# A change to a kernel

A Trainium2 kernel in raw Bass. Each change is traced through the code before it is run; then its result is given, and at the end why.

## The inputs

From the reference program:

~~~python
D_MODEL = 2048
BATCH = 1
SEQ = 256
DEPTH = 1
GRID_W = 64
CTX_LEN = 256
D_MIX = D_MODEL
D_ATTN = D_MIX // 2
D_RWKV = D_MIX - D_ATTN
HEAD_DIM = 64
N_HEADS_A = D_ATTN // HEAD_DIM
N_KV_HEADS = 4
GQA_GROUP = N_HEADS_A // N_KV_HEADS
WINDOW = 128
BLOCK = 128
BAND = BLOCK + 2 * WINDOW
ROPE_BASE = 10000.0
RWKV_HEAD = 64
N_HEADS_R = D_RWKV // RWKV_HEAD
D_DECAY_LORA = max(32, int(round(1.8 * D_RWKV ** 0.5 / 32)) * 32)
D_AAA_LORA = max(32, int(round(1.8 * D_RWKV ** 0.5 / 32)) * 32)
D_GATE_LORA = max(32, int(round(0.6 * D_RWKV ** 0.8 / 32)) * 32)
D_FF = -(-(8 * D_MODEL) // (3 * 256)) * 256
NORM_EPS = 1e-6
LNX_EPS = 64e-5
MASK_VALUE = -1e30
ATTN_SPLITS = (D_ATTN, N_KV_HEADS * HEAD_DIM, N_KV_HEADS * HEAD_DIM)
RWKV_SPLITS = (D_RWKV, D_RWKV, D_RWKV, D_DECAY_LORA, D_DECAY_LORA, D_AAA_LORA, D_AAA_LORA, D_GATE_LORA)
D_IN_ATTN = sum(ATTN_SPLITS)
D_IN_RWKV = sum(RWKV_SPLITS)
D_IN = D_IN_ATTN + D_IN_RWKV
F32 = jnp.float32
DEPTH_2 = 2
def setup_inputs(seed=0):
    out = dict(first_inputs(seed))
    for name, value in second_inputs(seed + 1).items():
        if name != "x":
            out[name + "_2"] = value
    return out
def setup_inputs(seed=0):
    import zlib
    import numpy as np
    out = dict(_drawn_inputs(seed))
    spreads = {}
    factors = {'attn_sink': 8.0,
     'k_a': 4.019,
     'lnx_g': 7.203,
     'lnx_b': 8.0,
     'norm_b_2': 8.0,
     'mem_norm_g_2': 8.0,
     'kv_norm_g_2': 8.0,
     'final_norm_g_2': 2.727}
    for name, (base, spread) in spreads.items():
        noise = np.random.default_rng([zlib.crc32(name.encode()), seed]).standard_normal(out[name].shape)
        drawn = base * np.exp(spread * noise) if base else spread * noise
        out[name] = jnp.asarray(drawn.astype(out[name].dtype))
    for name, factor in factors.items():
        out[name] = (out[name] * factor).astype(out[name].dtype)
    return out
~~~

## The kernel

This version passes the check below. Parts that the changes do not touch are left out, as marked.

~~~python
import itertools
from collections import Counter
from contextlib import ExitStack
import numpy as np
import concourse.bass as bass
from concourse import mybir
F32 = mybir.dt.float32
F32R = mybir.dt.float32r
ALU = mybir.AluOpType
ACT = mybir.ActivationFunctionType
AX = mybir.AxisListType
MUL, ADD, SUB, MAX = ALU.mult, ALU.add, ALU.subtract, ALU.max
T = 256
# ... lines 14 to 18 left out
SEMAPHORES = (
    [f"raw{i}" for i in range(NRAW)]
    + ["hi", "lo_v", "lo_g", "mm", "ada_mm", "ada_v"]
    + [f"ld_mem{i}" for i in range(4)] + ["ld_const", "ld_c", "ld_c2", "ld_ctx", "ld_x", "ld_attn", "ld_rwkv", "ld_gup", "ld_x2", "ld_ret", "ld_x3", "ld_dil"]
# ... lines 23 to 25 left out
    + ["silu_s", "silu_v", "part_s", "ada_end", "mod_v"]
# ... lines 27 to 32 left out
    + ["out_mm", "out_s", "out_v", "sp_hi", "sp_lo_v", "sp_lo_g"]
    + ["glu_s", "glu_v", "glu_hi", "glu_lo", "res_v", "fin_v"]
    + ["mh_mm", "mh_s", "mh_v", "rh_mm", "rh_s", "rh_v", "rh_g", "dh_mm", "dh_s", "dh_v"]
)
# ... lines 37 to 44 stand in the diff
BESIDE_FFN = (1, 0)
LATE = 41
# ... lines 47 to 53 stand in the diff
    def add(name, nts, kgs=range(4)):
        names.extend((name, nt, kg) for nt in nts for kg in kgs)
    for kg, before in enumerate(BESIDE_NORM):
        names += [*itertools.islice(modulation, before), ("w_k", 0, kg)]
    for name, nts, beside in BESIDE:
        for w in [(name, nt, kg) for nt in nts for kg in range(4)]:
            names += [w, *itertools.islice(modulation, beside)]
# ... lines 61 to 66 left out
    def in_turns(name_a, a, name_b, b):
        names.extend(t for kg in range(4) for t in ((name_a, a, kg), (name_b, b, kg)))
# ... lines 69 to 95 left out
    for j, (name, nt, kg) in enumerate(names):
# ... lines 97 to 153 left out
class Program:
    own_sem = None
    end_sem = None
    def __init__(self, mem, io, out, sems, table, e=None):
        self.A, self.io, self.out, self.sems, self.table = mem.__getitem__, io, out, sems, table
# ... lines 159 to 163 left out
    def sig(self, name, key, by=1):
        self.count[name] += by
        if self.live:
            assert self.table[name, key] == self.count[name], (name, key)
        else:
            assert (name, key) not in self.table, (name, key)
            self.table[name, key] = self.count[name]
        return self.sems[name]
    def wait_ge(self, name, key):
        if not self.live:
            return
        v = self.table[name, key]
        if v > self.seen.get(name, 0):
            self.seen[name] = v
            self.e.wait_ge(self.sems[name], v)
    def own(self):
        return self.sig(self.own_sem, self.count[self.own_sem])
    def wait_own(self):
        if self.count[self.own_sem]:
            self.wait_ge(self.own_sem, self.count[self.own_sem] - 1)
# ... lines 184 to 200 left out
    def cst(self, name, n):
        o = COLS[name]
        return self.cs[:, o:o + n]
    def names(self):
        A = self.A
        self.cs = A("const")
        self.ident, self.ones, self.blk = self.cst("ident", 128), self.cst("ones", 128), self.cst("blk", 128)
        self.tm = [A("tm")[:, i, :] for i in range(4)]
        self.rst = [A("rst")[:, i, :] for i in range(2)]
        self.xt, self.mix, self.mod, self.sc, self.sc16 = A("x"), A("mix"), A("mod"), A("sc"), A("sc16")
        self.gs, self.cols, self.phc = A("gs"), A("cols"), A("phc")
        self.acts = {"HA": (A("hah"), A("hal")), "HB": (A("hbh"), A("hbl"))}
# ... lines 213 to 215 left out
        self.ready, self.freed, self.big_freed, self.tok = {}, {}, {}, {}
        self.m32 = A("hal32").rearrange("p (c n) -> p c n", c=16)
        wk = A("work")
        self.work4 = [wk[:, 1024 * i:1024 * i + 1024].rearrange("p (c n) -> p c n", c=4) for i in range(7)]
# ... lines 220 to 226 stand in the diff
        self.wdad = wk[:, 6144:7168].rearrange("p (c n) -> p c n", c=2)
        self.gd = wk[:, 7168:7680].rearrange("p (c n) -> p c n", c=2)
        self.kT, self.qT, self.rT = A("xk"), A("hb_q"), A("hb_r")
        self.ts, self.ts_rem = self.cst("ts", 56), A("tsr")
# ... lines 231 to 235 left out
        self.parts = [wk[:, 7168 + 256 * i:7424 + 256 * i] for i in range(2)]
        self.sink = self.cst("sink", 16)
        self.yT = self.mix[:, 8:16, :]
# ... lines 239 to 264 left out
    def schedule(self):
        self.begin()
        modulation, memory = self.ada_all(), self.memory_kv()
        rest(self.squares(0))
# ... lines 269 to 275 stand in the diff
        run_all((memory, 1), (limited(modulation, 16), 1), (self.normed(2, 2, "HA"), 1))
        self.token_shift_gains()
        both = [(fb, 0, "B", 128 * fb, "both", 0) for fb in range(2)]
# ... lines 279 to 281 left out
        begun = [limited(g, n) for before in BESIDE_NORM for g, n in ((modulation, before), (key_value[0], 1))]
# ... lines 283 to 287 left out
        run_all((chain(*key_value[:4]), 1), (limited(modulation, 24), 2))
        run_all((chain(*key_value[4:]), 1), (limited(modulation, 32), 2))
        rest(self.after(lora_and_kv[0], modulation, (2,)))
# ... lines 291 to 293 left out
        run_all((limited(dense, 4), 1), (limited(modulation, 8), 2))
# ... lines 295 to 304 left out
        self.sums = None
        outs = [self.gemm("w_out", n, range(4), xonly if n < 4 else self.halved("B", "HA"), "v" if n < 4 else "v2",
                          lambda j, n=n: self.ev_x(j, n, 2, 3)) for n in range(8)]
# ... lines 308 to 317 stand in the diff
                value = self.gemm("ffn3", j, range(4), self.halved("B", "HA"), "v", lambda g, j=j, k0=k0: self.swiglu(g, j, 2 * (j - 2 * k0)))
                if j:
                    rest(self.after(chain(gate, value), modulation, (0,) if part else BESIDE_FFN))
# ... lines 321 to 346 left out
    def after(self, g, other, counts):
        counts = itertools.cycle(counts)
        for _ in g:
            rest(limited(other, next(counts)))
# ... lines 351 to 357 stand in the diff
                    self.ada_tile(t)
                else:
                    self.next_tile("adaT", nt, kg)
                if before and kg == 0:
                    self.ada_part(*before)
                if before and kg == 2:
                    self.ada_sum(before[0])
                    before = None
                if kg == 3 and nt in BY_PE:
# ... lines 367 to 374 stand in the diff
    def squares(self, r):
        yield from range(6)
    def next_tile(self, name, nt, kg):
# ... lines 378 to 380 left out
        assert (t.name, t.nt, t.kg) == (name, nt, kg), (t.name, t.nt, t.kg, name, nt, kg)
        self.split_ahead(i)
        return t
    def split_ahead(self, i=None):
        for j in range(self.split, min((self.i if i is None else i) + AHEAD + 1, self.gate)):
            if TILES[j].kind != "raw":
                self.split_tile(TILES[j])
            elif TILES[j].name == "adaT":
# ... lines 389 to 391 left out
        pass
    def raw_of(self, t):
        return self.A("raw")[:, t.j % NRAW, 0:4 * t.w]
# ... lines 395 to 403 stand in the diff
        return 6 if R < 2 else 2 + R % 2 if R < 10 else 7
    def rope_out(self, R):
        at = T * (R % 2) if R >= 10 else 0
        return self.G(self.rope_bank(R))[:, at:at + T]
    def silu(self, again):
        pass
    def ada_tile(self, t):
        pass
    def ada_part(self, nt, last):
        pass
    def ada_sum(self, nt):
        pass
    def ada_rows(self, t):
        pass
    def gemm(self, name, nt, kgs, outs, frees, ev, w=256, kbase=0):
# ... lines 419 to 423 left out
        for b, at in enumerate(job.banks):
# ... lines 425 to 427 left out
        for at, kg in enumerate(kgs):
# ... lines 429 to 450 left out
    def dense(self):
# ... lines 452 to 465 left out
        outs = [(0, 256 * fb, "B", 32 * fb, "HA", 0) for fb in range(2)]
# ... lines 467 to 647 left out
        for tiles, after in groups:
# ... lines 649 to 657 left out
    def pipeline_tight(self, groups):
        before = None
        for tiles, after in groups:
# ... lines 661 to 669 left out
            before = after([m for m, _ in made])
# ... lines 671 to 721 left out
    def project(self, name, which, r, heads, beside):
        outs = [(0, 256 * fb, "B", 128 * fb, "wide", 0) for fb in range(2)]
# ... lines 724 to 748 left out
class Tensor(Program):
# ... lines 750 to 780 left out
    def ada_tile(self, t):
        raw = self.raw_of(t).rearrange("p (c n) -> p c n", c=4)
        nt = BY_PE[t.nt]
# ... lines 784 to 793 left out
    def ada_sum(self, nt):
        self.wait_ge("part_s", nt)
        part = self.part(nt)
        for fb in range(2):
            m = self.e.matmul(self.G(self.ada_bank(nt))[:, 256 + 2 * fb:258 + 2 * fb], part[:, 128 * fb:128 * fb + 128], self.cst("sel", 2),
                              start=True, stop=True, skip_group_check=True)
        m.then_inc(self.sig("ada_end", nt), 1)
# ... lines 801 to 1210 left out
        at = lambda m: self.ring[m % len(self.ring)]
# ... lines 1212 to 1244 left out
class Scalar(Program):
    own_sem, end_sem = "own_s", "end_s"
    def act(self, out, in_, func, **kw):
        return self.e.activation(out, in_, func, **kw)
    def begin(self):
        self.wait_ge("ld_const", 0)
        self.act(self.tm[0][:, 0:32], self.cst("c", 32), ACT.Tanh, scale=0.5).then_inc(self.sig("silu_s", 0), 1)
# ... lines 1252 to 1273 left out
    def normed(self, k, r, dst):
# ... lines 1275 to 1277 left out
        for c in range(16):
# ... lines 1279 to 1284 left out
            else:
                a = self.act(hi[:, c, :], tmp, ACT.Copy)
            a.then_inc(self.sig("n_hi", (k, c)), 1)
# ... lines 1288 to 1301 stand in the diff
        hi, lo = self.hi_lo(t)
        self.wait_ge(f"raw{t.j % NRAW}", t.j)
        if t.n >= NW:
# ... lines 1305 to 1307 left out
        self.act(hi, self.raw_of(t), ACT.Copy).then_inc(self.sig("hi", t.n), 1)
# ... lines 1309 to 1316 left out
    def ev_shift2(self, job, dst, c, f):
        self.wait_ge("mm", job.n)
        self.wait_ge("gain_v", "ts")
        for fb in range(2):
            self.act(dst[:, c + fb, :], self.G(job.banks[fb]), ACT.Copy,
                     scale=self.ts_rem[:, f + fb:f + fb + 1]).then_inc(self.sig("own_part", (job.key, fb)), 1)
    def rope_raw(self, R, bank, off, w, scale, key):
        if R >= 4:
            self.wait_ge("rope_v", (R - 4, "add"))
        self.act(self.tm[R % 4], self.G(bank)[:, off:off + w], ACT.Copy, scale=scale).then_inc(self.sig("ev_s", key), 1)
# ... lines 1327 to 1342 left out
    def ev_r(self, job, n):
        self.wait_ge("mm", job.n)
        self.wait_fence(self.hb_free)
        for fb in range(2):
            f = 2 * n + fb
            self.act(self.rT[:, f, :], self.G(job.banks[0])[:, 256 * fb:256 * fb + 256], ACT.Copy,
                     scale=self.ts_rem[:, f:f + 1]).then_inc(self.sig("own_part", (job.key, fb)), 1)
    def ev_gd(self, job):
        self.wait_ge("mm", job.n)
        self.wait_ge("ada_end", BY_PE[-1])
        for fb in range(2):
            self.act(self.gd[:, fb, :], self.G(job.banks[0])[:, 256 * fb:256 * fb + 256], ACT.Copy,
                     scale=self.ts_rem[:, 26 + fb:27 + fb]).then_inc(self.sig("own_part", (job.key, fb)), 1)
        for fb in range(2):
            self.wait_ge("ev_v", (job.key, fb - 1))
            self.act(self.gd[:, fb, :], self.gd[:, fb, :], ACT.Tanh, scale=0.5).then_inc(self.sig("own_part", (job.key, "t", fb)), 1)
    def attn(self):
# ... lines 1360 to 1366 left out
        def soft(j):
            c, p, k = j // 2, self.pbuf[j % 2], 8 * (j % 8)
            self.wait_ge("at_v", (j, "nm"))
            for half in range(2):
                self.act(p[:, half, :], p[:, half, :], ACT.Exp, bias=self.cols[:, k + 2 + half:k + 3 + half],
                         accum_out=self.cols[:, k + 4 + half:k + 5 + half]).then_inc(self.sig("at_s", (j, half, "e")), 1)
# ... lines 1373 to 1381 left out
        def result(j):
            c, qb = divmod(j, 2)
            if qb:
                self.wait_ge("at_mm", (j, "o"))
                self.act(self.mix[:, c, :], self.X(3)[:, 0:256], ACT.Copy).then_inc(self.sig("at_s", (c, "out")), 1)
# ... lines 1387 to 1403 left out
    def rwkv_load(self):
        self.wait_ge("mod_v", LATE - 1)
        self.e.dma_start(self.A("aup"), self.io["a_up"]).then_inc(self.sig("ld_rwkv", 0, 16), 16)
# ... lines 1407 to 1409 left out
        for i, (dst, name) in enumerate((("rwc", "rwkv_c"), ("wup", "w_up"), ("w0r", "w0"))):
            self.e.dma_start(self.A(dst), self.io[name]).then_inc(self.sig("ld_rwkv", i + 1, 16), 16)
    def rwkv_lora(self):
        self.wait_ge("ev_v", (("w_wa", 0, 0), 1))
        self.wait_ge("mod_v", LATE - 1)
        f, b = (self.wdad[h].rearrange("p l (o n) -> p l o n", o=2) for h in HALF)
        to_f, to_b = (self.A("lora")[h].rearrange("p l (o n) -> p l o n", o=2) for h in HALF)
        self.act(to_f[:, 0], f[:, 0], ACT.Tanh).then_inc(self.sig("kk_s", "lora0"), 1)
        self.act(to_b[:, 0], b[:, 0, :, ::-1], ACT.Tanh).then_inc(self.sig("kk_s", "lora1"), 1)
# ... lines 1419 to 1422 left out
    def key_norms(self):
        self.wait_fence(self.hb_free)
        for c in range(8):
            if c >= 2:
                self.wait_ge("kk_mm", c - 2)
            self.act(self.A("sq2")[:, c % 2, :], self.kT[:, c, :], ACT.Square, scale=self.cst("k_k", 8)[:, c:c + 1]).then_inc(self.sig("kk_s", ("sq", c)), 1)
# ... lines 1429 to 1435 left out
    def key_scales(self):
        inverse = self.A("inv")
        self.wait_ge("mm", self.used["HA"])
        for c in range(8):
            self.wait_ge("kk_v", "rc")
            self.act(self.A("sq")[:, c, :].rearrange("p (b h n) -> p b h n", b=4, h=2),
                     inverse[:, :, c, :].unsqueeze(3).to_broadcast([128, 4, 2, 64]), ACT.Copy).then_inc(self.sig("kk_s", ("wide", c)), 1)
            yield
    def bonus_begin(self):
        self.wait_ge("pre_mm", (7, "lw"))
        self.wait_ge("pre_v", (7, "lw1"))
        self.e.dma_start(self.A("gup"), self.io["g_up"][0:128, :]).then_inc(self.sig("ld_gup", 0, 16), 16)
        self.e.dma_start(self.A("gup2")[96:128, :], self.io["g_up"][128:160, :]).then_inc(self.sig("ld_gup", 1, 16), 16)
# ... lines 1449 to 1451 left out
    def bonus_a(self, c, k):
# ... lines 1453 to 1455 left out
        for d in range(2):
            at = 32 + 8 * d + c
            self.act(self.th[:, c % 2, d, :], self.ps[:, k + d, 0:256], ACT.Tanh, bias=self.cols[:, at:at + 1],
                     scale=0.5).then_inc(self.sig("out_s", (c, "th" if d else "th0")), 1)
    def bonus_k(self, c):
        rk = self.rk[:, c % 4, :]
        self.wait_ge("out_v", (c, "rk0"))
        self.act(rk, rk, ACT.Identity, scale=self.cols[:, 16 + c:17 + c], bias=self.cols[:, 24 + c:25 + c]).then_inc(self.sig("out_s", (c, "rk1")), 1)
# ... lines 1464 to 1471 left out
    def pre_lw(self, n, k):
        lw = self.A("lw")
        self.wait_ge("pre_v", (n, "lw1"))
        self.act(lw, lw, ACT.Tanh, scale=0.5).then_inc(self.sig("pre_s", (n, "lw0")), 1)
        self.wait_ge("pre_s", (n, "lw0"))
        self.act(lw, lw, ACT.Identity, scale=-0.5 * DECAY, bias=self.A("hk")[:, 16:17]).then_inc(self.sig("pre_s", (n, "lw")), 1)
    def pre_ab(self, n, k):
# ... lines 1479 to 1483 left out
        self.act(t, t, ACT.Tanh, scale=0.5).then_inc(self.sig("pre_s", (n, "t")), 1)
    def pre_decay(self, n, k):
# ... lines 1486 to 1489 left out
        self.act(self.joint["Pinv"], L, ACT.Exp, scale=-1.0).then_inc(self.sig("pre_s", (n, "Pinv")), 1)
# ... lines 1491 to 1535 left out
    def split_mix(self, key, dst, c, n, src):
# ... lines 1537 to 1540 left out
        else:
# ... lines 1542 to 1544 left out
            if key[1] >= 4:
                self.wait_ge("mh_v", (7 if b else 3, "mix"))
            elif b:
                self.wait_ge("dh_v", (4 * key[1] + 3, "mix"))
            else:
                self.wait_ge("rh_g", 2 * key[1] + 1)
        self.act(self.acts[dst][0][:, c:c + n, :], self.mix[:, src:src + n, :], ACT.Copy).then_inc(self.sig("sp_hi", key), 1)
# ... lines 1552 to 1558 stand in the diff
        if n >= 3:
            self.wait_ge("sum_mm", (r, n - 3))
        self.wait_ge("ev_v", job.emptied)
        self.act(self.work4[4 + n % 3][:, 0:2, :], self.xt[:, 2 * n:2 * n + 2, :], ACT.Square).then_inc(self.sig("sq_s", (r, n)), 1)
    def root_of_sums(self, r):
        self.root(r)
    def glu_gate(self, job, j):
# ... lines 1566 to 1571 left out
        self.act(s[:, 0:2, :], s[:, 2:4, :], ACT.Tanh, scale=0.5).then_inc(self.sig("glu_s", (j, "th")), 1)
# ... lines 1573 to 1581 left out
    def begin_retention(self):
        self.wait_fence(self.f4)
        self.e.dma_start(self.phc[:, 0:512], self.io["ret_c"]).then_inc(self.sig("ld_ret", 0, 16), 16)
# ... lines 1585 to 1587 left out
    def recall_on(self, m, lay, n, i):
        self.ring_free(m)
        at = 8 * lay + n
        self.wait_ge(f"spill{at % 6}", at)
        self.e.dma_start(self.ring[m % len(self.ring)],
                         self.io["mem_keep"][lay, n].rearrange("p (c n) -> p c n", c=2)).then_inc(self.sig(f"recall{i}", m, 16), 16)
    def finish_on(self, kind, job, m):
        dst = self.ring[m % len(self.ring)]
        self.wait_ge("mm", job.n)
        if kind[:3] != "rot":
            self.ring_free(m)
            self.act(dst, self.low(job), ACT.Copy).then_inc(self.sig("ev_s", (job.key, "low")), 1)
            if kind == "gated":
                self.wait_ge("ev_v", (job.key, 0))
                self.act(dst, self.gate_sum, ACT.Tanh, scale=0.5).then_inc(self.sig("ev_s", (job.key, "th")), 1)
        else:
            for c in range(2):
                R = self.ropes + c
                if R >= 4:
                    self.wait_ge("rope_v", (R - 4, "add"))
                self.act(self.tm[R % 4], self.G(job.banks[c])[:, T:2 * T], ACT.Copy, scale=ROT_SCALE[kind]).then_inc(
                    self.sig("ev_s", (job.key, ("low", c))), 1)
    def mem_head(self, h, mk, mv, mq, mg, ch):
# ... lines 1611 to 1620 left out
        for qb in range(2):
            pq = p[:, 256 * qb:256 * qb + 256]
            self.act(pq, pq, ACT.Exp, bias=self.cols[:, k + 2 + qb:k + 3 + qb], scale=1.0 / 16,
                     accum_out=self.cols[:, k + 4 + qb:k + 5 + qb]).then_inc(self.sig("mh_s", (h, qb, "e")), 1)
# ... lines 1625 to 1629 left out
    def ret_head(self, h, mq, mk, mv, mg, c, last):
# ... lines 1631 to 1636 left out
        self.e.dma_start(self.dec[h % 2], self.io["decay"][h]).then_inc(self.sig(f"ld_dec{h % 2}", h, 16), 16)
# ... lines 1638 to 1644 left out
    def begin_dilated(self):
        self.wait_fence(self.f8)
        self.e.dma_start(self.io["x_keep"], self.xt).then_inc(self.sig("st_x", 0, 16), 16)
        self.e.dma_start(self.phc[:, 0:1152], self.io["dil_c"]).then_inc(self.sig("ld_dil", 0, 16), 16)
        self.wait_ge("st_x", 0)
    def dil_head(self, ms, c, h, last):
        for qb in range(2):
# ... lines 1652 to 1656 left out
            self.act(p, p, ACT.Exp, bias=self.cols[:, k + 1:k + 2], scale=128 ** -0.5,
                     accum_out=self.cols[:, k + 2:k + 3]).then_inc(self.sig("dh_s", (u, "e")), 1)
# ... lines 1659 to 1665 left out
    def reload_x2(self):
        self.wait_fence(self.f9)
        self.e.dma_start(self.xt, self.io["x_keep"]).then_inc(self.sig("ld_x3", 0, 16), 16)
class Vector(Program):
    own_sem, end_sem = "own_v", "end_v"
    def tt(self, out, a, b, op):
        return self.e.tensor_tensor(out, a, b, op)
    def stt(self, *a):
        return self.e.scalar_tensor_tensor(*a)
# ... lines 1675 to 1679 left out
    def begin(self):
        self.wait_ge("silu_s", 0)
        self.stt(self.sc, self.tm[0][:, 0:32], 1.0, self.cst("c", 32), ADD, MUL).then_inc(self.sig("silu_v", "a"), 1)
        self.wait_ge("silu_v", "a")
        self.ts1(self.sc, self.sc, 0.5, None, MUL).then_inc(self.sig("silu_v", "b"), 1)
        self.wait_ge("silu_v", "b")
        self.e.tensor_copy(self.sc16.rearrange("p (k n) -> p k n", n=16),
                           self.sc.unsqueeze(2).to_broadcast([128, 32, 16])).then_inc(self.sig("silu_v", "sc16"), 1)
# ... lines 1688 to 1701 left out
    def normed(self, k, r, dst):
# ... lines 1703 to 1705 left out
        if k == 3:
            self.wait_ge("mod_v", 39)
            self.stt(self.gs[:, 0:16], self.mods[:, 4, 0, :], 1.0, self.cst("norm2", 16), ADD, MUL).then_inc(self.sig("gain_v", "g2"), 1)
# ... lines 1709 to 1712 left out
        for c in range(16):
# ... lines 1714 to 1722 left out
            self.stt(tmp, src[:, c, :], gain[:, c:c + 1], self.rst[r % 2], MUL, MUL).then_inc(self.sig("n_tmp", (k, c)), 1)
# ... lines 1724 to 1728 left out
    def norm_lo(self, k, dst, c):
        tmp, hi, lo = self.norm_tm(k, c)[0], self.acts[dst][0][:, c, :].bitcast(F32), self.acts[dst][1][:, c, :]
        if k in SHIFTED:
            self.wait_ge("n_hi", (k, c))
            self.stt(lo, tmp, self.shift(k)[:, c:c + 1], hi, ADD, SUB).then_inc(self.sig("n_lo_v", (k, c)), 1)
        elif c % 2 == 0:
            self.wait_ge("n_hi", (k, c))
            self.tt(lo, tmp, hi, SUB).then_inc(self.sig("n_lo_v", (k, c)), 1)
    def wait_lo(self, k, c):
        self.wait_ge("n_lo_v" if k in SHIFTED or c % 2 == 0 else "n_lo_g", (k, c))
    def wait_x(self, c):
# ... lines 1740 to 1772 stand in the diff
        b = self.cst("ada_b", 96)[:, 2 * nt:2 * nt + 2].unsqueeze(2).to_broadcast([128, 2, 2])
        self.wait_ge("ada_end", nt)
        self.tt(dst, src, b, ADD).then_inc(self.sig("mod_v", nt), 1)
    def split_tile(self, t):
        if t.n % 2 == 0:
            hi, lo = self.hi_lo(t)
            self.wait_ge(f"raw{t.j % NRAW}", t.j)
            self.wait_ge("hi", t.n)
            self.tt(lo, self.raw_of(t), hi.bitcast(F32), SUB).then_inc(self.sig("lo_v", t.n), 1)
    def modulation(self):
        self.wait_ge("mod_v", 15)
        for t, at in ((0, 0), (1, 16)):
            self.stt(self.gs[:, at:at + 16], self.mods[:, 1, t, :], 1.0, self.cst("norm1", 16), ADD, MUL).then_inc(
# ... lines 1786 to 1794 left out
    def shifted(self, dst, src, f, nseq, key, between):
        d3, s3 = (v.rearrange("p (q n) -> p q n", q=nseq) for v in (dst, src))
        self.stt(d3[:, :, 1:T], s3[:, :, 0:T - 1], self.ts[:, f:f + 1], d3[:, :, 1:T], MUL, ADD).then_inc(self.sig("ev_v", between), 1)
        self.wait_ge("ev_v", between)
        self.stt(d3[:, :, 0:T - 1], s3[:, :, 1:T], self.ts[:, 28 + f:29 + f], d3[:, :, 0:T - 1], MUL, ADD).then_inc(self.sig("ev_v", key), 1)
# ... lines 1800 to 1803 left out
    def rope_rest(self, R, dst, sin):
        raw = self.tm[R % 4]
        self.wait_ge("rope_mm", R if R < 10 else R | 1)
        self.wait_ge("rope_g", R)
        self.tt(raw, self.rope_out(R), sin, MUL).then_inc(self.sig("rope_v", (R, "sin")), 1)
        self.wait_ge("rope_v", (R, "sin"))
        self.tt(dst, dst, raw, ADD).then_inc(self.sig("rope_v", (R, "add")), 1)
# ... lines 1811 to 1830 left out
    def attn(self):
        negative = self.gs[:, 16:32]
        def scores(j):
# ... lines 1834 to 1843 left out
            self.stt(nm, mx, -1.0, negative[:, 2 * c:2 * c + 2], MUL, ALU.min).then_inc(self.sig("at_v", (j, "nm")), 1)
# ... lines 1845 to 1871 left out
    def rwkv_begin(self):
        cols = self.cols
        self.wait_fence(self.f0)
        hk = self.A("hk")
        self.e.memset(self.PP[:, :, :, 0], 1.0).then_inc(self.own(), 1)
        self.e.memset(hk[:, 16:17], -0.5 * DECAY).then_inc(self.own(), 1)
        kac = self.cst("k_a", 8)
        self.ts1(cols[:, 16:24], kac, 0.5, None, MUL).then_inc(self.own(), 1)
        for d in range(2):
            self.ts1(hk[:, 8 * d:8 * d + 8], kac, 0.5, None, MUL).then_inc(self.own(), 1)
        self.ts1(cols[:, 24:32], kac, -1.0, 2.0, MUL, ADD).then_inc(self.own(), 1)
        self.ts1(cols[:, 32:48], self.cst("a0", 16), 0.5, None, MUL).then_inc(self.own(), 1)
# ... lines 1884 to 1892 left out
    def key_scales(self):
        for c in range(8):
            self.wait_ge("kk_mm", ("in", c))
            self.stt(self.A("kk")[:, c, :], self.kT[:, c, :], self.cst("k_k", 8)[:, c:c + 1], self.G(c % 2), MUL, MUL).then_inc(
# ... lines 1897 to 1916 left out
    def pre_ab(self, n, k):
# ... lines 1918 to 1920 left out
        self.tt(self.x16(self.joint["t"]), self.bank16(k), bcol(self.cst("a0", 16), 16, 64), ADD).then_inc(self.sig("pre_v", (n, "ab1")), 1)
    def pre_decay(self, n, k):
        t, u, kk, tk = self.joint["t"], self.joint["u"], self.A("kk"), self.tokens(n)
        self.wait_ge("pre_s", (n, "t"))
        for d in range(2):
            self.stt(u[:, d], t[:, d], 1.0, kk[:, :, tk[d]], ADD, MUL).then_inc(self.sig("pre_v", (n, f"u{d}")), 1)
    def pre_kd(self, n):
        t, t16, tk = self.joint["t"], self.x16(self.joint["t"]), self.tokens(n)
        self.wait_ge("pre_v", (n, "u1"))
        self.stt(t16, t16, -1.0, bcol(self.A("hk")[:, 0:16], 16, 64), ADD, MUL).then_inc(self.sig("pre_v", (n, "tb")), 1)
        self.wait_ge("pre_v", (n, "tb"))
        for d in range(2):
            self.stt(t[:, d], t[:, d], 1.0, self.kT[:, :, tk[d]], ADD, MUL).then_inc(self.sig("pre_v", (n, f"kd{d}")), 1)
# ... lines 1934 to 2057 left out
    def ev_x(self, job, n, gate, r):
# ... lines 2059 to 2062 left out
        if job.wide:
            parts = [(fb, self.G(job.banks[fb])[:, T * low:T * low + T], fb if low else ("high", fb)) for low in range(2) for fb in range(2)]
        else:
            parts = [(fb, self.G(job.banks[0])[:, T * fb:T * fb + T], fb - 1) for fb in range(2)]
# ... lines 2067 to 2100 left out
    def finish_on(self, kind, job, m):
        dst = self.ring[m % len(self.ring)]
# ... lines 2103 to 2105 left out
        elif kind == "gated":
# ... lines 2107 to 2113 left out
            self.stt(dst, dst, 1.0, g, ADD, MUL).then_inc(self.sig("ev_v", (job.key, "p")), 1)
# ... lines 2115 to 2117 left out
        else:
            for c in range(2):
                raw = self.tm[(self.ropes + c) % 4]
                self.wait_ge("ev_s", (job.key, ("low", c)))
                self.stt(raw, self.G(job.banks[c])[:, 0:T], ROT_SCALE[kind], raw, MUL, ADD).then_inc(self.sig("ev_v", (job.key, c)), 1)
# ... lines 2123 to 2125 left out
    def softmax_rows(self, name, of, acts, p, k, scale):
# ... lines 2127 to 2129 left out
        self.ts1(nm, mx, -scale, None, MUL).then_inc(self.sig(name, (*of, "nm")), 1)
# ... lines 2131 to 2134 left out
    def mem_head(self, h, mk, mv, mq, mg, ch):
# ... lines 2136 to 2155 left out
        self.tt(self.mix[:, ch:ch + 2, :], self.X(2).rearrange("p (c n) -> p c n", c=2), g, MUL).then_inc(self.sig("mh_v", (h, "mix")), 1)
        yield
    def ret_head(self, h, mq, mk, mv, mg, c, last):
# ... lines 2159 to 2174 left out
        self.tt(o, self.X(1).rearrange("p (c n) -> p c n", c=2), rr.unsqueeze(1).to_broadcast([128, 2, 256]), MUL).then_inc(
            self.sig("rh_v", (h, "o")), 1)
        yield
    def dil_head(self, ms, c, h, last):
# ... lines 2179 to 2197 left out
        self.tt(self.mix[:, h, :], self.X(ob)[:, 0:256], g[:, c, :], MUL).then_inc(self.sig("dh_v", (h, "mix")), 1)
        yield
class Gpsimd(Program):
    own_sem, end_sem = "own_g", "end_g"
    def tt(self, out, a, b, op):
        return self.e.tensor_tensor(out, a, b, op)
# ... lines 2204 to 2212 left out
    def split_tile(self, t):
        if t.n % 2:
            hi, lo = self.hi_lo(t)
            self.wait_ge(f"raw{t.j % NRAW}", t.j)
            self.wait_ge("hi", t.n)
            self.tt(lo, self.raw_of(t), hi.bitcast(F32), SUB).then_inc(self.sig("lo_g", t.n), 1)
    def ev_mem(self, job, m):
        self.wait_ge("ev_v", (job.key, 0))
        self.e.dma_start(self.io["mem_keep"][m // 8, m % 8], self.spill[m % 6]).then_inc(self.sig(f"spill{m % 6}", m, 16), 16)
    def rope_cos(self, R, raw, dst, cos):
        self.wait_ge(*raw)
# ... lines 2224 to 2234 left out
    def split_mix(self, key, dst, c, n, src):
        if not (key[0] in ("w_out_a", "w_out_b") and key[1] % 2 == 0):
            hi, lo = (v[:, c:c + n, :] for v in self.acts[dst])
            self.wait_ge("sp_hi", key)
            self.tt(lo, self.mix[:, src:src + n, :], hi.bitcast(F32), SUB).then_inc(self.sig("sp_lo_g", key), 1)
# ... lines 2240 to 2250 left out
        dst = self.ring[m % len(self.ring)]
# ... lines 2252 to 2262 left out
class Sync(Program):
    def schedule(self):
        A, io = self.A, self.io
        self.e.dma_start(self.cs[:, 0:NCONST], io["consts"]).then_inc(self.sig("ld_const", 0, 16), 16)
        for q in range(4):
            self.e.dma_start(self.m32[:, 4 * q:4 * q + 4, :], io["memT"][:, 4 * q:4 * q + 4, :]).then_inc(self.sig(f"ld_mem{q}", 0, 16), 16)
        quarters = {start + 4 * q: (dst, src, name, q) for start, dst, src, name in
                    ((20, self.mix[:, 0:16, :], "ctxT", "ld_ctx"), (52, self.xt, "xT", "ld_x")) for q in range(4)}
        for t in TILES:
# ... lines 2272 to 2280 stand in the diff
                for end in ("end_mm", "end_s", "end_v", "end_g"):
                    self.wait_ge(end, RWKV_DONE)
            if t.j >= NRAW:
                old = TILES[t.j - NRAW]
                if old.kind == "raw":
                    self.wait_ge("ada_mm" if old.name == "ada" else "ada_v", old.a)
# ... lines 2287 to 2289 left out
            src = io[t.name][t.nt, t.kg] if t.kind != "tail" else io[t.name][t.kg]
            self.e.dma_start(self.raw_of(t), src.rearrange("p c n -> p (c n)")).then_inc(self.sig(f"raw{t.j % NRAW}", t.j, 16), 16)
# ... lines 2292 to 2306 left out
def memory(nc, base):
    m = {}
    def at(name, off, shape, dt=F32):
        m[name] = nc.alloc_sbuf_tensor_at(name, [128, *shape], dt, offset=base + off)[:]
    K = 1024
# ... lines 2312 to 2314 left out
    x, hbh, hbl, hah, hal, mx = 56 * K, 72 * K, 88 * K, 104 * K, 120 * K, 136 * K
# ... lines 2316 to 2324 left out
    at("mod", c + 4128, [192])
# ... lines 2326 to 2328 left out
    at("cols", c + 5280, [64])
# ... lines 2330 to 2335 left out
    at("tm", c + 2048, [4, T])
    c += 6144
    at("work", c, [7680])
# ... lines 2339 to 2345 stand in the diff
    at("hb_r", hbh, [8, T])
    at("hb_q", hbh + 8192, [8, T])
    for i, n in enumerate(("X1", "BT1", "Xt1", "btok1", "ktok1", "AKA1", "ar1", "vtok1", "T1", "R", "U", "Z", "Pinv", "lw")):
        at(n, 4 * i * K, [1024])
    for i, n in enumerate(("t", "u", "ar0", "X0")):
        at(n, hal + 4 * i * K, [1024])
    for i, n in enumerate(("vtok0", "btok0")):
        at(n, hbh + 8 * K + 4 * i * K, [1024])
    for i, n in enumerate(("BT0", "Xt0", "ktok0", "AKA0")):
# ... lines 2355 to 2372 left out
def bass_program(nc, io, out):
    with ExitStack() as ctx:
# ... lines 2375 to 2379 left out
        for kind in (Sync, Tensor, Vector, Scalar, Gpsimd):
            kind(mem, io, out, sems, table).schedule()
        block = ctx.enter_context(nc.Block())
        block.sync(lambda e: Sync(mem, io, out, sems, table, e).schedule())
        block.tensor(lambda e: Tensor(mem, io, out, sems, table, e).schedule())
        block.vector(lambda e: Vector(mem, io, out, sems, table, e).schedule())
        block.scalar(lambda e: Scalar(mem, io, out, sems, table, e).schedule())
        block.gpsimd(lambda e: Gpsimd(mem, io, out, sems, table, e).schedule())
def tables():
# ... lines 2389 to 2419 left out
    parts = []
# ... lines 2421 to 2427 left out
    parts = [(i // (2 * n) == j // (2 * n)) & (i // n % 2 == 1) & (j // n % 2 == 0) for n in (1, 2, 4, 8, 16, 32)]
# ... lines 2429 to 2436 left out
def kernel(**inputs):
# ... lines 2438 to 2444 left out
    wo = np.concatenate([w_out[0:1024].reshape(16, 64, 2048)[heads].reshape(1024, 2048), w_out[1024:]], 0)
    tsc = []
    for n in ("ts_prev", "ts_next"):
        v = g[n][0]
        tsc.append(np.concatenate([columns(v[0:3328]), v[3328:3456][:, None], v[3360:3488][:, None]], 1))
    cc = np.stack([columns(g["c"][0]), columns(g["c_ctx"])], 2).reshape(128, 32)
    val = dict(sel=tab["sel"], ident=tab["ident"], ones=tab["ones"], blk=tab["blk"], rot32=tab["rot32"], rot128=tab["rot128"], c=cc,
               ada_b=columns(g["ada_b"][0]), norm1=columns(g["norm1_g"][0]), norm2=columns(g["norm2_g"][0]),
               final1=columns(g["final_norm_g"]), norm_a=columns(g["norm_a_2"][0]), norm_b=columns(g["norm_b_2"][0]),
               mem_g=columns(g["mem_norm_g_2"]), kv_g=columns(g["kv_norm_g_2"]), final2=columns(g["final_norm_g_2"]),
               ts=np.concatenate(tsc, 1), a0=np.concatenate([columns(g["a0"][0, d]) for d in range(2)], 1),
               k_k=columns(g["k_k"][0]), k_a=columns(g["k_a"][0]), r_k=columns(g["r_k"][0]), lnx_g=columns(g["lnx_g"][0]),
               lnx_b=columns(g["lnx_b"][0]), sink=np.broadcast_to(g["attn_sink"][0][heads][None, :], (128, 16)))
# ... lines 2458 to 2464 stand in the diff
        ada=tiled(np.concatenate([ada_w[:, 256 * nt:256 * nt + 256] for nt in BY_PE], 1)), adaT=ada_t, c_rows=c_rows, w_q=tiled(wq), w_ka=tiled(w_in[:, 1024:1280]), w_va=tiled(w_in[:, 1280:1536]),
        w_r=tiled(w_in[:, 1536:2560]), w_k=tiled(w_in[:, 2560:3584]), w_v=tiled(w_in[:, 3584:4608]),
        w_wa=tiled(w_in[:, 4608:4864]), w_gd=gd, w_out=tiled(wo), ffn1=tiled(g["ffn_w1"][0]), ffn3=tiled(g["ffn_w3"][0]),
# ... lines 2468 to 2470 left out
        a_up=g["a_up"][0].reshape(128, 1024), w0=np.repeat(g["w0"][0], 64, axis=0), g_up=g["g_up"][0], attn_c=tab["attn_c"], ret_c=tab["ret_c"],
        decay=tab["decay"], dil_c=tab["dil_c"], rwkv_c=tab["rwkv_c"])
    nc = _bacc.Bacc("TRN2", target_bir_lowering=False, num_devices=1)
    io, feed = {}, {}
    for name, a in arrays.items():
        a = np.ascontiguousarray(a)
        feed[f"in_{name}"] = a
        io[name] = nc.dram_tensor(f"in_{name}", a.shape, mybir.dt.from_np(a.dtype), kind="ExternalInput").ap()
    io["mem_keep"] = nc.dram_tensor("mem_keep", (2, 8, 128, 512), F32, kind="Internal").ap()
    io["x_keep"] = nc.dram_tensor("x_keep", (128, 16, T), F32, kind="Internal").ap()
# ... lines 2481 to 2485 left out
~~~

## The check

Each version is built for the chip and then run in the instruction-level simulator with its race detector on. The run must end, and the outputs must be finite and agree with the reference within bounds. A version can fail by a data race, a semaphore race, a deadlock, NaN or inf, wrong values, a read of memory that it has not written, or a refusal by the build. The simulator fills memory that was never written with NaN and refuses most reads of bytes that still belong to an earlier tile.

## Change 1, to the kernel above

~~~diff
--- before.py
+++ after.py
@@ -37,8 +37,7 @@
 class Tile:
     def __init__(self, j, name, nt, kg, w, kind, n, a):
         self.j, self.name, self.nt, self.kg, self.w, self.kind, self.n, self.a = j, name, nt, kg, w, kind, n, a
-BY_PE = range(0, 16, 2)
-MODULATION = [0, 2, 4, 1, 6, 3, 8, 5, 10, 7, 12, 9, 14, 11, 13, 15, *range(16, 48)]
+BY_PE = range(16)
 BESIDE_MEM = (1, 1, 1, 2)
 BESIDE_NORM = (1, 1, 1, 1)
 BESIDE = (("w_k", range(1, 4), 2), ("w_v", range(4), 2), ("w_wa", range(1), 2), ("w_ka", range(1), 1), ("w_va", range(1), 1), ("w_q", range(1), 2))
@@ -47,7 +46,7 @@
 EARLY = (4, 5, 0, 1, 2)
 def weight_stream():
     names = []
-    modulation = iter([("ada", BY_PE.index(nt), kg) if nt in BY_PE else ("adaT", nt, kg) for nt in MODULATION for kg in range(4)])
+    modulation = iter([("ada", BY_PE.index(nt), kg) if nt in BY_PE else ("adaT", nt, kg) for nt in range(48) for kg in range(4)])
     names.extend(itertools.islice(modulation, 4))
     for i, w in enumerate((f"mem{lay}", n, kg) for lay in range(2) for n in range(8) for kg in range(4)):
         names += [w, *itertools.islice(modulation, BESIDE_MEM[i % 4] if i < 48 else 1)]
@@ -220,7 +219,7 @@
         self.spill = [wk[:, 4096 + 512 * i:4608 + 512 * i] for i in range(6)]
         self.mods = self.mod.rearrange("p (s c t) -> p s t c", s=6, t=2)
         self.vT = A("vT")
-        self.silu_in = [self.mix[:, 16:24, :].rearrange("p c n -> p (c n)"), A("c1")]
+        self.silu_in = self.mix[:, 16:24, :].rearrange("p c n -> p (c n)")
         self.silu_half = [A("ch"), self.mix[:, 0:8, :].rearrange("p c n -> p (c n)")]
         self.kA = wk[:, 4096:5120].rearrange("p (c n) -> p c n", c=2)
         self.vA = wk[:, 5120:6144].rearrange("p (b n) -> p b n", b=4)
@@ -269,7 +268,7 @@
         rest(limited(modulation, 2))
         run_all((self.normed(0, 0, "HB"), 5), (limited(modulation, 2), 1))
         for r in (None, 1, 2):
-            if not r:
+            if r == 2:
                 self.silu(0)
             run_all((self.after(limited(memory, 16), modulation, BESIDE_MEM), 1), (self.squares(r) if r else iter(()), 1))
         self.modulation()
@@ -308,10 +307,11 @@
         self.rwkv_out(outs)
         self.f2 = self.fence()
         self.reload_x()
-        for g in outs:
+        for n, g in enumerate(outs):
+            if n == 5:
+                self.silu(1)
             rest(g)
         self.root_of_sums(3)
-        self.silu(1)
         for part, (k0, k1) in enumerate(((0, 4), (4, 8), (8, 11))):
             for j in range(2 * k0, 2 * k1):
                 gate = self.gemm("ffn1", j, range(4), self.halved("B", "HA"), "v", lambda g, j=j: self.glu_gate(g, j))
@@ -351,7 +351,7 @@
             yield
     def ada_all(self):
         before = None
-        for nt in MODULATION:
+        for nt in range(48):
             for kg in range(4):
                 if nt in BY_PE:
                     t = self.next_tile("ada", BY_PE.index(nt), kg)
@@ -367,8 +367,8 @@
                     before = (nt, t.a)
                 yield
     def row_sums(self, nt):
-        i = MODULATION.index(nt) % 4
-        return self.cols[:, 8 * i:8 * i + 8].rearrange("p (k f t) -> p k f t", k=2, f=2)
+        i = nt % 4
+        return self.cols[:, 4 * i:4 * i + 4].rearrange("p (k f) -> p k f", k=2)
     def ev_lora(self, job):
         self.spills_done()
         self.ev_shift2(job, self.wdad, 0, 24)
@@ -395,9 +395,9 @@
     def hi_lo(self, t):
         return self.A("wh")[:, t.n % NW, 0:4 * t.w], self.A("wl")[:, t.n % NW, 0:4 * t.w]
     def part(self, nt):
-        return self.parts[nt // 2 % 2]
+        return self.parts[nt % 2]
     def ada_bank(self, nt):
-        return (4, 5, 7)[nt // 2 % 3]
+        return (4, 5, 7)[nt % 3]
     def norm_tm(self, k, c):
         return (self.tm[2 * k - 2 + c % 2], 2) if k in (1, 2) else (self.tm[c % 4], 4)
     def rope_bank(self, R):
@@ -1288,14 +1288,11 @@
             yield
         yield
     def silu(self, again):
-        for t in range(1 if again else 2):
-            self.wait_ge("ld_c2" if again else "ld_c", t)
-            if t:
-                self.wait_ge("silu_v", ("rows", 0))
-            self.act(self.silu_half[again], self.silu_in[t], ACT.Tanh, scale=0.5).then_inc(self.sig("silu_s", ("rows", t + 2 * again)), 1)
+        self.wait_ge("ld_c2" if again else "ld_c", 0)
+        self.act(self.silu_half[again], self.silu_in, ACT.Tanh, scale=0.5).then_inc(self.sig("silu_s", ("rows", again)), 1)
     def ada_part(self, nt, last):
-        if nt >= 4:
-            self.wait_ge("ada_end", nt - 4)
+        if nt >= 2:
+            self.wait_ge("ada_end", nt - 2)
         self.wait_ge("ada_mm", last)
         self.act(self.part(nt), self.G(self.ada_bank(nt))[:, 0:256], ACT.Copy).then_inc(self.sig("part_s", nt), 1)
     def split_tile(self, t):
@@ -1552,7 +1549,7 @@
     def reload_x(self):
         self.wait_fence(self.f2)
         self.e.dma_start(self.xt, self.io["xT"]).then_inc(self.sig("ld_x2", 0, 16), 16)
-        self.e.dma_start(self.silu_in[0], self.io["c_rows"][0]).then_inc(self.sig("ld_c2", 0, 16), 16)
+        self.e.dma_start(self.silu_in, self.io["c_rows"]).then_inc(self.sig("ld_c2", 0, 16), 16)
     def ev_x(self, job, n, gate, r):
         if r is None:
             return
@@ -1740,33 +1737,24 @@
         if c in self.xdone:
             self.wait_ge(*self.xdone[c])
     def silu(self, again):
-        for t in range(1 if again else 2):
-            x = self.silu_in[t]
-            self.wait_ge("silu_s", ("rows", t + 2 * again))
-            self.stt(x, self.silu_half[again], 1.0, x, ADD, MUL).then_inc(self.sig("silu_v", ("rows", t + 2 * again)), 1)
+        self.wait_ge("silu_s", ("rows", again))
+        self.stt(self.silu_in, self.silu_half[again], 1.0, self.silu_in, ADD, MUL).then_inc(self.sig("silu_v", ("rows", again)), 1)
     def ada_rows(self, t):
         f, k = divmod(t.kg, 2)
-        raw, x = self.raw_of(t), self.silu_in[0]
+        raw = self.raw_of(t)
         self.wait_ge(f"raw{t.j % NRAW}", t.j)
-        if t.nt < 16:
-            self.wait_ge("silu_v", ("rows", 1))
-            self.e.scalar_tensor_tensor(self.silu_half[0][:, 0:1024], raw, 0.5, self.silu_in[1][:, 1024 * k:1024 * k + 1024], MUL, MUL,
-                                        accum_out=self.row_sums(t.nt)[:, k, f, 1:2]).then_inc(self.own(), 1)
-            self.wait_own()
-        self.wait_ge("silu_v", ("rows", 2 if t.nt >= LATE else 0))
-        self.e.scalar_tensor_tensor(raw, raw, 0.5, x[:, 1024 * k:1024 * k + 1024], MUL, MUL,
-                                    accum_out=self.row_sums(t.nt)[:, k, f, 0:1]).then_inc(self.sig("ada_v", t.a), 1)
+        self.wait_ge("silu_v", ("rows", int(t.nt >= LATE)))
+        self.e.scalar_tensor_tensor(raw, raw, 0.5, self.silu_in[:, 1024 * k:1024 * k + 1024], MUL, MUL,
+                                    accum_out=self.row_sums(t.nt)[:, k, f:f + 1]).then_inc(self.sig("ada_v", t.a), 1)
         if t.kg == 3:
             self.wait_ge("ada_v", t.a)
             self.ada_columns(t.nt)
     def ada_columns(self, nt):
-        n = 2 if nt < 16 else 1
-        r = self.row_sums(nt)[:, :, :, 0:n]
-        dst = self.mod[:, 4 * nt:4 * nt + 4].rearrange("p (f t) -> p f t", t=2)[:, :, 0:n]
-        b = self.cst("ada_b", 96)[:, 2 * nt:2 * nt + 2].unsqueeze(2).to_broadcast([128, 2, n])
+        r = self.row_sums(nt)
+        dst = self.mod[:, 4 * nt:4 * nt + 4].rearrange("p (f t) -> p f t", t=2)[:, :, 0]
         self.tt(dst, r[:, 0], r[:, 1], ADD).then_inc(self.own(), 1)
         self.wait_own()
-        self.tt(dst, dst, b, ADD).then_inc(self.sig("mod_v", nt), 1)
+        self.tt(dst, dst, self.cst("ada_b", 96)[:, 2 * nt:2 * nt + 2], ADD).then_inc(self.sig("mod_v", nt), 1)
     def ada_sum(self, nt):
         dst = self.mod[:, 4 * nt:4 * nt + 4].rearrange("p (f t) -> p f t", t=2)
         src = self.G(self.ada_bank(nt))[:, 256:260].rearrange("p (f t) -> p f t", t=2)
@@ -2272,9 +2260,8 @@
             if t.j in quarters:
                 dst, src, name, q = quarters[t.j]
                 self.e.dma_start(dst[:, 4 * q:4 * q + 4, :], io[src][:, 4 * q:4 * q + 4, :]).then_inc(self.sig(name, q, 16), 16)
-            if t.j == 6:
-                for i in range(2):
-                    self.e.dma_start(self.silu_in[i], io["c_rows"][i]).then_inc(self.sig("ld_c", i, 16), 16)
+            if t.j == 60:
+                self.e.dma_start(self.silu_in, io["c_rows"]).then_inc(self.sig("ld_c", 0, 16), 16)
             if t.j == 146:
                 self.e.dma_start(self.phc[:, 0:1024], io["attn_c"]).then_inc(self.sig("ld_attn", 0, 16), 16)
             if t.j == GATE:
@@ -2339,7 +2326,6 @@
     at("vT", c, [8, 512])
     wk = c
     at("kk", hah, [8, 512])
-    at("c1", hah, [2048])
     at("ch", hah + 8 * K, [2048])
     at("hal32", hal, [4096])
     at("hbl32", hbl, [4096])
@@ -2458,7 +2444,7 @@
     fmaj = lambda a: np.ascontiguousarray(a.T.reshape(16, 128, T).transpose(1, 0, 2))
     ada_w = g["ada_w"][0]
     ada_t = ada_w.T.reshape(48, 2, 128, 2, 4, 256).transpose(0, 1, 3, 2, 4, 5).reshape(48, 4, 128, 4, 256)
-    c_rows = np.stack([np.broadcast_to(v, (128, 2048)) for v in (g["c"][0], g["c_ctx"])])
+    c_rows = np.broadcast_to(g["c"][0], (128, 2048))
     gd = w_in[:, 4864:5024].reshape(4, 4, 128, 160).transpose(0, 2, 1, 3)
     arrays = dict(
         consts=np.concatenate([val[n] for n in COLS], 1), xT=fmaj(g["x"][0]), ctxT=fmaj(g["ctx"][0]), memT=fmaj(g["mem_2"][0]),
~~~

### Trace

1. The diff, hunk by hunk.
 - `BY_PE` becomes `range(16)` and `MODULATION` goes, so column tiles 0 to 15 all go through the PE and 16 to 47 through `adaT`.
 - `weight_stream` draws modulation tiles in order 0 to 47.
 - `silu_in` becomes the single buffer `mix[:, 16:24]`; `c1` goes.
 - `silu(0)` moves from the first trip (`r` None) to `r == 2`.
 - `silu(1)` moves from after `root_of_sums(3)` to before `outs[5]`.
 - `ada_all` iterates `range(48)`.
 - `row_sums` uses 4 columns per slot in `cols`, 16 in all; it had 8 per slot, 32 in all.
 - `part` and `ada_bank` index by `nt` instead of `nt // 2`.
 - Scalar `silu` and `ada_part` change: one activation, and a wait on `ada_end` of `nt - 2`.
 - `reload_x`, Vector `silu`, `ada_rows` and `ada_columns` handle one row set.
 - Sync loads `c_rows` at `t.j == 60`.
 - `c1` leaves the memory map, and `c_rows` becomes a (128, 2048) array.

2. Stream order against consumer order. The stream emits 4 modulation tiles, then each memory tile followed by (1, 1, 1, 2) modulation tiles for `i < 48`. The schedule consumes `limited(modulation, 2)`, then 2 more beside `normed(0, 0, "HB")`, then three trips of 16 memory tiles. Each trip takes 4 * (1+1+1+2) = 20 modulation tiles. The total is 4 + 60 = 64 on both sides, and `next_tile` asserts the name at each step. Both `weight_stream` and `ada_all` changed together, so the tile names agree.

3. Does `silu(0)` still precede the first `adaT` row sum? The first `adaT` tile is now (16, 0), modulation index 64. At the start of the `r == 2` trip 4 + 40 = 44 tiles are consumed. `split_ahead` reaches `adaT` tiles early, but index 64 lies behind 20 more modulation tiles and 17 memory tiles. `AHEAD` is in a left-out line; the printed code does not show it reaching 37 tiles. The load at `t.j == 60` precedes that on Sync, since 44 modulation and 32 memory tiles make stream position 76. This closes as far as printed.

4. Part buffers. `ada_part(nt)` writes `parts[nt % 2]`. The Tensor reader of that slot is `ada_sum(nt - 2)`, which ends in `m.then_inc(self.sig("ada_end", nt), 1)`. Scalar waits `ada_end` of `nt - 2`. For nt = 2 it waits for 0 and for nt = 15 it waits for 13. Closed.

5. PSUM banks. `(4, 5, 7)[nt % 3]` gives nt 0, 1, 2, 3 banks 4, 5, 7, 4. The old code gave the same rotation over the even numbers, so the depth is three in both. The Tensor wait before reuse lies in the left-out lines 784 to 793.

6. When does a PE column tile finish? In `ada_all`, at `kg == 3` of a PE tile, `before = (nt, t.a)` and then `yield`. Only the next column tile carries it on: at its `kg == 0` comes `self.ada_part(*before)`, and at its `kg == 2` comes `self.ada_sum(before[0])`.
 - First trip: tiles (0, 0) to (0, 3) are indices 0 to 3. `ada_part(0)` comes with index 4 and `ada_sum(0)` with index 6.
 - Middle: nt = 7 ends at index 31, and its sum comes with index 34.
 - Last: nt = 15 ends at index 63, so `ada_part(15)` comes with index 64 and `ada_sum(15)` with index 66.

7. Who needs nt = 15? Straight after the three trips the schedule calls `self.modulation()`. Vector's version opens with `self.wait_ge("mod_v", 15)`. At that call exactly 64 modulation tiles, indices 0 to 63, have been consumed (step 2). The generator is paused at the `yield` of (15, 3) with `before` set. Could the 65th to 67th tiles already have run? The stream places index 64 after memory tile 48, and the schedule takes that one in the later `run_all((memory, 1), (limited(modulation, 16), 1), ...)`. The assertion in `next_tile` would reject an earlier draw.

8. Who increments `mod_v`? Printed producers are `ada_sum` and `ada_columns`, both Vector. Key 15 now comes only from Vector `ada_sum(15)`, which Vector issues while consuming index 66, after `modulation()` in its own program. Before the call, `ada_sum` has run for 0 to 14, fifteen increments. The table gives key 15 the count reached at `ada_sum(15)`, at least 16. Look-ahead `ada_columns` for nt = 16, if it ran, would come before key 15 in the count and only raise the required value by the same one. The wait therefore always asks for an increment that stands behind it on the same engine.

9. Does the old order show the same gap? `MODULATION` ended its first sixteen with 14, 11, 13, 15, where 15 was an `adaT` tile. PE tile 14 was followed by 11, whose kg 0 and kg 2 finished it. Tile 15 was finished by `ada_columns` at its own `kg == 3`. All sixteen were complete at index 63, so that wait was already satisfiable, and putting tile 15 through the PE is what breaks it.

10. Can anything skip the wait? In the dry pass `wait_ge` returns without checking, so the table is built without complaint. In the live pass `v > self.seen.get(name, 0)` holds because no wait printed before it asks for so much. `modulation` is called plainly and must write `gs`, so it runs when called. Vector queues its own instructions in order; the Trainium skill's overview says each engine has its own instruction stream and synchronises through semaphores, so nothing else can supply this increment.

11. Remaining places, briefly.
 - `silu(1)` before `outs[5]`: `ld_c2` is issued in `reload_x` on Scalar, earlier and behind only fence f2. Vector reads `silu_half[1]` after `silu_s`. No cycle is seen.
 - `ada_columns`: `dst` is [128, 2] with stride 2, while `r[:, 0]` and the bias slice are [128, 2]; shapes agree.
 - `row_sums` reaches `cols` 0 to 15, inside the 64 columns.
 - `mod` column t = 1 is left unwritten for nt from 16 up, as in the old code, where n was 1 there.
 - `c_rows` broadcast is made contiguous by `ascontiguousarray`, and 2048 fits `silu_in` (8 * 256).

12. Weighing. Steps 6 to 8 give a certain self-wait on every schedule: Vector stops at `wait_ge("mod_v", 15)`, the `gs` gains are not written, and the other engines stall behind it. No earlier access in the printed lines was found to race. The forecast is a hang in the run.

Verdict before the run: it deadlocks (chance of passing: 5 in 100).

### Result

The version deadlocked.

~~~text
DeadlockException: Deadlock detected!
simulate(): machine quiescent with 47 timeline(s) still parked — deadlock:
  core 0 I-33201: parked on SemWait { wait: SyncWait { sync_type: semaphore, id: 153, ant_name: Some("mod_v"), wait_mode: sem_ge_imm, wait_value: Some(17), wait_reg: None }, receive_overhead_ns: 7 }
  core 0 I-38577: parked on SemWait { wait: SyncWait { sync_type: semaphore, id: 159, ant_name: Some("n_tmp"), wait_mode: sem_ge_imm, wait_value: Some(17), wait_reg: None }, receive_overhead_ns: 8 }
  core 0 I-418: parked on SemWait { wait: SyncWait { sync_type: semaphore, id: 111, ant_name: Some("ada_v"), wait_mode: sem_ge_imm, wait_value: Some(2), wait_reg: None }, receive_overhead_ns: 0 }
  core 0 I-43077: parked on SemWait { wait: SyncWait { sync_type: semaphore, id: 165, ant_name: Some("ev_v"), wait_mode: sem_ge_imm, wait_value: Some(12), wait_reg: None }, receive_overhead_ns: 8 }
[cut]
~~~

## Trying a fix

Steps 6 to 8 found it. I-33201 parks on `mod_v` for 17: sixteen PE tiles plus, likely, a looked-ahead `ada_columns(16)`. A repair must issue part and sum of tile 15 before `modulation()`; `ada_all` is the place, because all engines share it.

~~~diff
--- before.py
+++ after.py
@@ -366,4 +366,8 @@
                 if kg == 3 and nt in BY_PE:
                     before = (nt, t.a)
+                    if nt == BY_PE[-1]:
+                        self.ada_part(*before)
+                        self.ada_sum(nt)
+                        before = None
                 yield
     def row_sums(self, nt):
~~~

At index 63 Scalar now copies part 15, Tensor sums it and Vector adds the bias, so `mod_v` key 15 stands before the wait. The waits on `ada_mm`, `part_s` and `ada_end` order the three, and `before = None` prevents a second signal. The risk is a wait in the left-out lines of `ada_tile`, or a fault of the moved `silu` calls that the deadlock hid; both seem small. Chance of passing: 83 in 100.

The patched version passed the check.

The run confirms that flushing tile 15 before the `yield` lets Vector pass its wait; the patched version was not run on a chip. This cures the fault and keeps the change whole. For tile 15 alone, the copy and the sum are now issued at its own `kg == 3` and not during the next column tile. That `ada_columns(16)` made up the count of 17 rests on the left-out value of `AHEAD`, as the try's "likely" says.

## Why change 1 failed

The deciding rule comes from the code: an engine's in-order stream must not wait on an increment that stands later in the same stream. In the older kernel tile 15 was an `adaT` tile, which `ada_columns` finished at its own `kg == 3`, and PE tile 14 was followed by tile 11, so no unfinished tile was left at `self.modulation()`. A chip would hang too (not run).

The trace in hindsight. Steps 6 to 8 decided it, and they hold. Steps 3 and 5 rested on left-out lines (`AHEAD`, and the Tensor wait before bank reuse); the patched version keeps both places and passes the simulator, so neither held a second fault that the check reports. The same holds for the earlier `silu(1)` in step 11.

To carry over. When a change moves the last item of a phase onto a path that finishes each item only while the next is processed, check that it is flushed before the phase's consumer waits, in that engine's own program order.
